# A change to a kernel

A Trainium2 kernel in raw Bass. Each change is traced through the code before it is run; then its result is given, and at the end why.

## The inputs

From the reference program:

~~~python
D_MODEL = 1024
BATCH = 1
SEQ = 256
DEPTH = 2
N_MIXERS = 2
N_HEADS = 16
HEAD_DIM = D_MODEL // N_HEADS
BLOCK_Q = 128
POOL_WINDOWS = (2, 4, 8, 16)
N_POOL_GROUPS = len(POOL_WINDOWS)
POOL_GROUP = D_MODEL // N_POOL_GROUPS
D_FF = 2816
PLE_DIM = 256
EPS = 1e-6
CHUNK = 64
Q_BLOCK = 128
ROPE_THETA = 10000.0
LN_EPS = 1e-5
RMS_EPS = 1e-6
DN_ALPHA = (2 * DEPTH) ** 0.25
DN_BETA = (8 * DEPTH) ** -0.25
N_MLA = (DEPTH + 1) // 2
N_DSA = DEPTH // 2
MLA_HEADS = 8
MLA_NOPE = 128
MLA_ROPE = 64
MLA_V = 128
MLA_Q_RANK = 384
MLA_KV_RANK = 256
MLA_IN = MLA_Q_RANK + MLA_KV_RANK + MLA_ROPE
DSA_HEADS = 8
DSA_HEAD_DIM = D_MODEL // DSA_HEADS
IDX_HEADS = 8
IDX_DIM = 64
DSA_TOPK_MAX = 256
DSA_HD = DSA_HEADS * DSA_HEAD_DIM
DSA_IN = 3 * DSA_HD + IDX_HEADS * IDX_DIM + IDX_DIM + IDX_HEADS
PEER_HEADS = 8
PEER_NKEYS = 128
PEER_EXPERTS = PEER_NKEYS * PEER_NKEYS
PEER_QDIM = 256
PEER_TOPK = 16
PEER_TOK_BLOCK = 128
_drawn_inputs = setup_inputs
def setup_inputs(seed=0):
    out = dict(first_inputs(seed))
    for name, value in second_inputs(seed + 1).items():
        if name != "x":
            out[name + "_2"] = value
    return out
def setup_inputs(seed=0):
    import zlib
    import numpy as np
    out = dict(_drawn_inputs(seed))
    spreads = {}
    factors = {'q_norm': 3.008,
     'k_norm': 3.19,
     'norm_ple': 3.528,
     'mla_q_norm_2': 8.0,
     'mla_kv_norm_2': 8.0}
    for name, (base, spread) in spreads.items():
        noise = np.random.default_rng([zlib.crc32(name.encode()), seed]).standard_normal(out[name].shape)
        drawn = base * np.exp(spread * noise) if base else spread * noise
        out[name] = __import__('jax').numpy.asarray(drawn.astype(out[name].dtype))
    for name, factor in factors.items():
        out[name] = (out[name] * factor).astype(out[name].dtype)
    return out
~~~

## The kernel

This version passes the check below. Parts that the changes do not touch are left out, as marked.

~~~python
import numpy as np
from contextlib import ExitStack, contextmanager
import concourse.bass as bass
from concourse import mybir
F32 = mybir.dt.float32
F32R = mybir.dt.float32r
U32 = mybir.dt.uint32
ALU = mybir.AluOpType
ACT = mybir.ActivationFunctionType
AX_X = mybir.AxisListType.X
P = 128
D = 1024
T = 256
TB = T // P
KD = D // P
# ... lines 16 to 41 left out
ARENA = NK * T
# ... lines 43 to 46 left out
A_FFN = 24576
# ... lines 48 to 96 left out
Q_EARLY = 5
class Tally:
    def __init__(self, eng, start=()):
        self.eng, self.at, self.step, self.i = eng, dict(start), {}, None
    def value(self, sem):
        v = self.at.get(sem.name, 0)
        return v if self.i is None else v + self.step.get(sem.name, 0) * self.i
    def after(self, sem, n=1):
        self.at[sem.name] = self.at.get(sem.name, 0) + n
        return self.value(sem)
    skip = after
    @contextmanager
    def loop(self, turns, steps):
        base = dict(self.at)
        self.step = {s.name: n for s, n in steps}
        with self.eng.Fori(0, turns) as i:
            self.i = i
            yield i
        for name in set(self.at) | set(self.step):
            grew = self.at.get(name, 0) - base.get(name, 0)
            assert grew == self.step.get(name, 0), (name, grew, self.step.get(name, 0))
            self.at[name] = base.get(name, 0) + grew * turns
        self.i, self.step = None, {}
def program(nc, stream, x_in_dram, consts, stickc, poolc, scalec, ropec, lnc, subkeys, out):
    with ExitStack() as ctx:
        base = -(-nc.sbuf_base // 32) * 32
        hots_at = base + 4 * ARENA
        raw_at = hots_at + 4 * 2 * KD * T
        arena = ctx.enter_context(nc.sbuf_tensor("arena", [P, ARENA], F32))
        first_hot = ctx.enter_context(nc.sbuf_tensor("first_hot", [P, HOT, 4, NK], F32))
        second_hot = ctx.enter_context(nc.sbuf_tensor("second_hot", [P, HOT, 4, NK], F32))
# ... lines 128 to 135 stand in the diff
        def sb(name, shape, dt=F32):
            return ctx.enter_context(nc.sbuf_tensor(name, shape, dt))
        def sem(name):
            return ctx.enter_context(nc.semaphore(name))
        x = sb("x", [P, TB, D])
        w_hi = sb("w_hi", [P, SPLIT, UNIT], F32R)
        cst = sb("cst", [P, N_CONST])
        zero = sb("zero", [1, P], F32R)
        small = sb("small", [P, 96])
        stats = sb("stats", [P, 48])
        pad = sb("pad", [P, 2048])
        hot = sb("hot", [P, 4, T])
        rank = sb("rank", [P, 112])
        rank_u = sb("rank_u", [P, 80], U32)
        ps = ctx.enter_context(nc.psum_tensor("ps", [P, 8, 512], F32))
        landed = [sem(f"landed{s}") for s in range(RAW)]
        hi_done = sem("hi_done")
        lo_done = sem("lo_done")
        unit_used = sem("unit_used")
        x_in, consts_in, stick_in, pool_in, rope_in, ln_in, subkeys_in = (
            sem(n) for n in ("x_in", "consts_in", "stick_in", "pool_in", "rope_in", "ln_in", "subkeys_in"))
        act_step = sem("act_step")
        dve_step = sem("dve_step")
        pool_step = sem("pool_step")
        pool_past = sem("pool_past")
        x_ready = sem("x_ready")
        stat_ready = sem("stat_ready")
        mean_ready = sem("mean_ready")
        var_ready = sem("var_ready")
        rstd_ready = sem("rstd_ready")
        rows_ready = sem("rows_ready")
        turned = sem("turned")
        turned_hi = sem("turned_hi")
# ... lines 169 to 174 stand in the diff
        h_lo_ready = sem("h_lo_ready")
        z_done = sem("z_done")
        ln_done = sem("ln_done")
        soft_done = sem("soft_done")
        z_used = sem("z_used")
        stay_ready = sem("stay_ready")
        c_done = sem("c_done")
        c_used = sem("c_used")
        w_exp = sem("w_exp")
        w_ready = sem("w_ready")
        o_done = sem("o_done")
        o_hi = sem("o_hi")
        i_done = sem("i_done")
        relu_done = sem("relu_done")
        relu_used = sem("relu_used")
        s_done = sem("s_done")
        s_used = sem("s_used")
        max_ready = sem("max_ready")
        e_done = sem("e_done")
        p_ready = sem("p_ready")
        p_turned = sem("p_turned")
        p_kept = sem("p_kept")
        scores_done = sem("scores_done")
        work_kept = sem("work_kept")
        scores_taken = sem("scores_taken")
        best_ready = sem("best_ready")
        gates_exp = sem("gates_exp")
        ranks_ready = sem("ranks_ready")
        hot_ready = sem("hot_ready")
        hot1_done = sem("hot1_done")
        hot2_done = sem("hot2_done")
        hot3_done = sem("hot3_done")
        gates_done = sem("gates_done")
        gates_used = sem("gates_used")
        eh_hi = sem("eh_hi")
        eh_ready = sem("eh_ready")
        out_done = sem("out_done")
        relay_in = [sem(f"relay_in{s}") for s in range(RELAY_IN)]
        relay_out = [sem(f"relay_out{s}") for s in range(RELAY_OUT)]
        relay_turned = sem("relay_turned")
        query_kept = sem("query_kept")
        score_kept = sem("score_kept")
        index_ready = sem("index_ready")
        row_in = [sem(f"row_in{s}") for s in range(ROW_RING)]
        up_copied = [sem(f"up_copied{s}") for s in range(2)]
        dot_done = sem("dot_done")
        gelu_done = sem("gelu_done")
        weight_ready = sem("weight_ready")
        diag_ready = sem("diag_ready")
        up_used = sem("up_used")
        ident = cst[:, IDENT:IDENT + P]
        iota = cst[:, IOTA:IOTA + P]
        def area(at, n):
            return arena[:, at:at + n]
        def tok(at, n):
            return area(at, TB * n).rearrange("p (b n) -> p b n", b=TB)
        def blk(at, n, w=T):
            return area(at, n * w).rearrange("p (k t) -> p k t", k=n)
        def acc(s, n=D):
            return ps[:, 4 * s:4 * s + 4, :].rearrange("p (b h) c -> p b (h c)", b=TB)[:, :, 0:n]
        diag, sq = tok(A_XN, P), tok(A_SQ, D)
        xT = blk(A_XN, KD)
# ... lines 237 to 242 stand in the diff
        ln_g, ln_b = pad[:, 0:D], pad[:, D:2 * D]
        N_PAIRS = HEADS // 2
        near = pad[:, 0:HOT * 4 * NK].rearrange("p (s n) -> p s n", n=NK)
        both_rows = nc.dram_tensor("both_rows", [NK * NK, 2 * D], F32)
        index = area(E_INDEX, PICKS).bitcast(U32)
        dots, gelus, gates, weights = (hot[:, n, :] for n in range(4))
        diags, row = blk(E_DIAG, DIAG_RING, NK), blk(E_ROWS, ROW_RING, 2 * D)
        def item_units(n):
            u = Q_EARLY + n
            return [] if n % 2 or u >= 2 * H2 else [v for v in (u, u + 1) if v < 2 * H2]
        block = ctx.enter_context(nc.Block())
        @block.sync
        def _(sp):
            sp.dma_start(x[:, :, :], x_in_dram.rearrange("(b p) d -> p b d", b=TB)).then_inc(x_in, 16)
            for u in range(RAW):
                sp.dma_start(raw[:, u, :], stream[u]).then_inc(landed[u], 16)
            with sp.Fori(1, -(-N_MAIN // RAW)) as i:
                for s in range(RAW):
                    sp.wait_ge(unit_used, i * RAW + (s - RAW + 1))
                    sp.dma_start(raw[:, s, :], stream[i * RAW + s]).then_inc(landed[s], 16)
            sp.wait_ge(x_ready, TB * (4 * DEPTH + 2 * DEPTH))
            sp.dma_start(out.rearrange("(b p) d -> p b d", b=TB), x[:, :, :]).then_inc(out_done, 16)
            sp.wait_ge(out_done, 16)
        @block.gpsimd
        def _(pool):
            t = Tally(pool)
            pool.dma_start(cst[:, :], consts).then_inc(consts_in, 16)
            pool.wait_ge(consts_in, 16)
            def power(src, dst, n):
                pool.wait_ge(var_ready, t.after(var_ready))
                pool.tensor_tensor(small[:, dst:dst + n], small[:, src:src + n],
# ... lines 274 to 318 left out
            def stick_breaking():
                m = area(A_STICKC, PAIR).unsqueeze(1).broadcast_to([P, 2, PAIR])
                soft = blk(A_SOFT, 4, PAIR)
# ... lines 322 to 350 left out
            for i in range(DEPTH):
# ... lines 352 to 380 left out
                with t.loop(T // (4 * HOT) - 1, [(gates_done, HOT), (pool_step, 1), (hot1_done, HOT)]) as n:
# ... lines 382 to 395 left out
        def _(act):
            t = Tally(act, {unit_used.name: -SPLIT})
# ... lines 398 to 401 left out
            def split(n=1):
                for _ in range(n):
                    u = units[0]
                    units[0] += 1
                    act.wait_ge(landed[u % RAW], t.after(landed[u % RAW], 16))
                    free = t.after(unit_used)
                    if u >= SPLIT:
                        act.wait_ge(unit_used, free)
                    act.activation(w_hi[:, u % SPLIT, :], raw[:, u % RAW, :], ACT.Copy).then_inc(hi_done, 1)
            def unit_steps(n):
                return [(landed[s], 16 * n // RAW) for s in range(RAW)] + [(unit_used, n)]
# ... lines 413 to 422 left out
            def turned_high(gain=None, banks=4):
                for b in range(banks):
                    act.wait_ge(turned, t.after(turned))
                    if gain is None:
                        ins = act.activation(act_hi[:, 2 * b:2 * b + 2, :], ps[:, 4 + b, :], ACT.Copy)
                    else:
                        for k in (2 * b, 2 * b + 1):
                            ins = act.activation(act_hi[:, k, :], ps[:, 4 + b, (k % 2) * T:(k % 2) * T + T],
                                                 ACT.Copy, scale=cst[:, gain + k:gain + k + 1])
                    ins.then_inc(turned_hi, 1)
            def turned_ln(n):
                for b in range(4):
                    act.wait_ge(turned, t.after(turned))
                    for k in (2 * b, 2 * b + 1):
                        g = G_LN + 2 * KD * n + k
                        ins = act.activation(xT[:, k, :], ps[:, 4 + b, (k % 2) * T:(k % 2) * T + T], ACT.Identity,
                                             scale=cst[:, g:g + 1], bias=cst[:, g + KD:g + KD + 1])
                    step(ins)
                    act.activation(act_hi[:, 2 * b:2 * b + 2, :], xT[:, 2 * b:2 * b + 2, :],
                                   ACT.Copy).then_inc(turned_hi, 1)
            def keep_turned(dst, banks, gain=1.0):
                for n, b in enumerate(banks):
                    act.wait_ge(turned, t.after(turned))
                    act.activation(dst[:, 512 * n:512 * n + 512], ps[:, b, :], ACT.Copy,
                                   scale=gain).then_inc(turned_kept, 1)
            def product_done():
                act.wait_ge(unit_used, t.value(unit_used))
            def keep_acc(dst, s, n=D, func=ACT.Copy):
                product_done()
                for b in range(TB):
                    ins = act.activation(dst[:, b, :], acc(s, n)[:, b, :], func)
                ins.then_inc(acc_kept, 1)
            def norm(g, pending=0, first=False):
                squares(pending, first)
                turned_high(G_NORM + KD * g)
# ... lines 458 to 470 stand in the diff
            def stick_breaking():
                ln = blk(A_LN, 8, PAIR)
                for first in range(0, N_PAIRS, STICK_GROUP):
                    group = range(first, first + STICK_GROUP)
                    for p in group:
                        act.wait_ge(z_done, t.after(z_done))
                        m = ln[:, 2 * (p % 4):2 * (p % 4) + 2, :]
                        step(act.activation(m, ps[:, 2 + 2 * (p % 3):4 + 2 * (p % 3), 0:PAIR], ACT.Abs))
                        ins = act.activation(m, m, ACT.Exp, scale=-1.0)
                    step(ins)
                    for p in group:
                        m = ln[:, 2 * (p % 4):2 * (p % 4) + 2, :]
                        act.activation(m, m, ACT.Ln, bias=cst[:, ONE:ONE + 1]).then_inc(ln_done, 1)
                for p in range(N_PAIRS + 1):
                    if p < N_PAIRS:
                        act.wait_ge(c_used, t.after(c_used))
                        w = logw[:, 2 * p:2 * p + 2, :]
                        act.activation(w, w, ACT.Exp).then_inc(w_exp, 1)
                    if p >= 1:
                        heads_high(p - 1, 4 + (p - 1) % 4)
            def heads_high(k, bank):
                act.wait_ge(o_done, t.after(o_done))
                act.activation(act_hi[:, k, :], ps[:, bank, 0:T], ACT.Copy).then_inc(o_hi, 1)
            def attention(sm_at, pt_at):
                sm, pT = blk(sm_at, H2, PAIR), blk(pt_at, H2, PAIR)
                for n in range(H2 + 2):
                    if n < H2:
                        act.wait_ge(max_ready, t.after(max_ready))
                        for b, (lo, hi) in enumerate(((0, P), (P, PAIR))):
                            ins = act.activation(sm[:, n, lo:hi], sm[:, n, lo:hi], ACT.Exp,
                                                 bias=stats[:, 2 * n + b:2 * n + b + 1],
                                                 accum_out=stats[:, 16 + 2 * n + b:17 + 2 * n + b])
                        ins.then_inc(e_done, 1)
                    if 1 <= n <= H2:
                        act.wait_ge(p_turned, t.after(p_turned))
                        act.activation(pT[:, n - 1, :], ps[:, 4 + (n - 1) % 2, 0:PAIR], ACT.Copy).then_inc(p_kept, 1)
# ... lines 507 to 514 left out
            def gathered():
                used = t.value(unit_used)
                def keep_query(u):
                    act.wait_ge(unit_used, used + u + 1)
                    act.activation(area(E_Q + T * u, T), ps[:, 4 + u % 2, 0:T],
                                   ACT.Copy).then_inc(query_kept, 1)
                def keep_scores(h):
                    act.wait_ge(scores_done, t.after(scores_done))
                    act.activation(area(E_S + 512 * h, 512), ps[:, 6 + h % 2, :], ACT.Copy).then_inc(score_kept, 1)
# ... lines 524 to 532 left out
                def diagonals(g):
                    act.wait_ge(weight_ready, g + 1)
                    for p in range(GROUP * g, GROUP * g + GROUP):
                        if p >= DIAG_RING:
                            act.wait_ge(up_used, p - DIAG_RING + 1)
                        act.activation(diags[:, p % DIAG_RING, :], ident, ACT.Copy,
# ... lines 539 to 597 left out
            for i in range(DEPTH):
# ... lines 599 to 602 left out
                if i == 0:
# ... lines 604 to 606 left out
                    for b in range(TB):
                        ins = act.activation(c_tok[:, b, :], acc(0, 704)[:, b, :], ACT.Copy)
# ... lines 609 to 615 left out
                    for b in range(3):
                        act.wait_ge(turned, t.after(turned))
                        for k in range(2 * b, min(2 * b + 2, 5)):
                            ins = act.activation(act_hi[:, k, :], ps[:, 4 + b, (k % 2) * T:(k % 2) * T + T],
                                                 ACT.Copy, scale=cst[:, G_MLA + k:G_MLA + k + 1])
                        if b == 2:
                            ins = act.activation(area(M_KRT, T), ps[:, 6, T:2 * T], ACT.Copy)
# ... lines 623 to 625 left out
                    for b in range(TB):
                        ins = act.activation(tok(M_QR, 512)[:, b, :], ps[:, b, :], ACT.Copy)
# ... lines 628 to 630 left out
                    for b in range(4):
                        ins = act.activation(area(A_QT + 512 * b, 512), ps[:, 4 + b, :], ACT.Copy)
# ... lines 633 to 635 left out
                    for b in range(4):
                        ins = act.activation(area(A_KT + 512 * b, 512), ps[:, b, :], ACT.Copy)
# ... lines 638 to 642 left out
                else:
                    relu = blk(S_RELU, 2, PAIR)
# ... lines 645 to 656 left out
                    act.activation(area(S_KIT, T), ps[:, 2, 0:T], ACT.Copy).then_inc(turned_kept, 1)
# ... lines 658 to 678 left out
                for n in range(2 * H2):
                    act.wait_ge(unit_used, t.value(unit_used) + 1)
                    act.activation(area(E_Q + T * n, T), ps[:, 4 + n % 4, 0:T], ACT.Copy).then_inc(work_kept, 1)
                    split()
                for r in range(8):
                    act.wait_ge(scores_done, t.after(scores_done))
                    act.activation(area(E_S + 512 * r, 512), ps[:, 4 + r % 4, :], ACT.Copy).then_inc(work_kept, 1)
                def activate(c, j):
                    act.wait_ge(unit_used, t.value(unit_used) + 1)
# ... lines 688 to 691 left out
                with t.loop(NK // turn, [(scores_taken, PAIRS)] + unit_steps(turn)) as n:
# ... lines 693 to 703 left out
                act.activation(hot[:, 0:2, :].rearrange("p a t -> p (a t)"), ps[:, 4, :], ACT.Copy).then_inc(hot_ready, 1)
                act.wait_ge(turned, t.after(turned))
                act.activation(hot[:, 2, :], ps[:, 5, 0:T], ACT.Copy).then_inc(hot_ready, 1)
                act.activation(hot[:, 3, :], ps[:, 5, 0:T], ACT.Copy, scale=-1.0).then_inc(hot_ready, 1)
# ... lines 708 to 725 left out
                with t.loop(T // (4 * HOT) - 1, [(gates_done, HOT), (act_step, HOT), (hot3_done, HOT)]) as n:
# ... lines 727 to 737 left out
                def chunk_high(c, j):
                    act.activation(act_hi[:, j, :], keep[:, bass.ds(c, 1), :].rearrange("p a t -> p (a t)"),
                                   ACT.Copy).then_inc(eh_hi, 1)
                for j in range(RING):
                    chunk_high(j, j)
                with t.loop(NK // TURN, unit_steps(TURN)) as n:
# ... lines 744 to 752 left out
        def _(dve):
# ... lines 754 to 759 left out
            def split(n=1):
                for _ in range(n):
                    u = units[0]
                    units[0] += 1
                    dve.wait_ge(hi_done, t.after(hi_done))
                    dve.tensor_tensor(w_lo[:, u % RAW, :], raw[:, u % RAW, :],
                                      w_hi[:, u % SPLIT, :].bitcast(F32), ALU.subtract).then_inc(lo_done, 1)
            def product_done(pending=0):
                dve.wait_ge(unit_used, t.at[hi_done.name] + pending - SPLIT)
            def variance(b, at, eps):
                dve.wait_ge(stat_ready, t.after(stat_ready))
                dve.tensor_scalar(small[:, b:b + 1], small[:, at + b:at + b + 1], 1.0 / D, eps, ALU.mult,
                                  ALU.add).then_inc(var_ready, 1)
            def turned_low(gain=None):
                for b in range(4):
                    dve.wait_ge(turned_hi, t.after(turned_hi))
                    if gain is None:
                        ins = dve.tensor_tensor(act_lo[:, 2 * b:2 * b + 2, :].rearrange("p k t -> p (k t)"),
                                                ps[:, 4 + b, :],
                                                act_hi[:, 2 * b:2 * b + 2, :].rearrange("p k t -> p (k t)").bitcast(F32),
# ... lines 780 to 783 left out
                    ins.then_inc(act_ready, 1)
            def low_with_gain(k, src, gain):
                return dve.scalar_tensor_tensor(act_lo[:, k, :], src, cst[:, gain + k:gain + k + 1],
                                                act_hi[:, k, :].bitcast(F32), ALU.mult, ALU.subtract)
            def turned_ln():
                for b in range(4):
                    dve.wait_ge(turned_hi, t.after(turned_hi))
                    dve.tensor_tensor(act_lo[:, 2 * b:2 * b + 2, :], xT[:, 2 * b:2 * b + 2, :],
                                      act_hi[:, 2 * b:2 * b + 2, :].bitcast(F32), ALU.subtract).then_inc(act_ready, 1)
            def norm(g, pending=0, late=0):
                for b in range(TB):
                    variance(b, 8, EPS)
                    if b == 0 and pending == 1:
                        split()
                    dve.wait_ge(rstd_ready, t.after(rstd_ready))
                    dve.tensor_scalar(diag[:, b, :], ident, small[:, 16 + b:17 + b], None,
                                      ALU.mult).then_inc(rows_ready, 1)
                    if b < pending and pending > 1:
                        split()
                split(max(0, pending - TB) + late)
                turned_low(G_NORM + KD * g)
            def ffn():
                def relay(n):
                    dve.wait_ge(relay_in[n % RELAY_IN], 16 * (n // RELAY_IN + 1))
                    if n >= RELAY_OUT:
                        dve.wait_ge(relay_out[n % RELAY_OUT], 64 * (n // RELAY_OUT))
                    dve.transpose(area(A_RELAY_OUT + UNIT * (n % RELAY_OUT), UNIT)
                                  .rearrange("p (c k s) -> p c k s", c=4, k=KD),
                                  area(A_RELAY_IN + UNIT * (n % RELAY_IN), UNIT)
                                  .rearrange("p (k c r) -> p c k r", k=KD, c=4)).then_inc(relay_turned, 1)
                def relays(c):
                    for _ in range(RELAY_PLAN[c]):
# ... lines 816 to 825 stand in the diff
                    split(units_after)
                chunk(0)
                relays(0)
                for c in range(1, FC - 1):
                    chunk(c % 2)
                    relays(c)
                chunk(1, 1)
                product_done(1)
                for b in range(TB):
                    dve.scalar_tensor_tensor(x[:, b, :], acc(0)[:, b, :], 0.5, x[:, b, :], ALU.mult,
                                             ALU.add).then_inc(x_ready, 1)
            def head_norm(rows, scale, eps):
                dve.wait_ge(acc_kept, t.after(acc_kept))
                flat = rows.rearrange("p b n -> p (b n)")
                sqf = sq.rearrange("p b n -> p (b n)")
                step(dve.tensor_tensor(sqf, flat, flat, ALU.mult))
                split()
                step(dve.tensor_reduce(small[:, 32:64], sqf.rearrange("p (h d) -> p h d", d=HD), AX_X, ALU.add))
                dve.tensor_scalar(small[:, 32:64], small[:, 32:64], scale, eps, ALU.mult,
                                  ALU.add).then_inc(var_ready, 1)
                split(4)
                dve.wait_ge(rstd_ready, t.after(rstd_ready))
                heads = flat.rearrange("p (h d) -> p h d", d=HD)
                dve.tensor_tensor(heads, heads, small[:, 64:96].unsqueeze(2).broadcast_to([P, 32, HD]),
                                  ALU.mult).then_inc(rows_ready, 1)
                split(KD - 5)
            def heads_low(k, bank):
                dve.wait_ge(o_hi, t.after(o_hi))
                dve.tensor_tensor(act_lo[:, k, :], ps[:, bank, 0:T], act_hi[:, k, :].bitcast(F32),
                                  ALU.subtract).then_inc(act_ready, 1)
            def stick_breaking():
                ln, soft = blk(A_LN, 8, PAIR), blk(A_SOFT, 4, PAIR)
# ... lines 858 to 862 left out
                for p in range(N_PAIRS):
# ... lines 864 to 868 left out
                    dve.scalar_tensor_tensor(soft[:, s, :], z, 0.0, ln[:, r, :], ALU.max,
                                             ALU.add).then_inc(soft_done, 1)
# ... lines 871 to 878 left out
            def rope(dst, src, ra, rb, at, half):
# ... lines 880 to 889 left out
                dve.tensor_tensor(dst[:, :, :, 0:half], a1, b1, ALU.subtract)
                return dve.tensor_tensor(dst[:, :, :, half:2 * half], a2, b2, ALU.add)
# ... lines 892 to 894 left out
            def attention(sm_at, mask, scale):
                sm = blk(sm_at, H2, PAIR)
                parts = ((0, P), (P, PAIR))
                for n in range(H2 + 3):
                    if n < H2:
                        dve.wait_ge(s_done, t.after(s_done))
                        ins = dve.scalar_tensor_tensor(sm[:, n, :], ps[:, n % 4, 0:PAIR], scale, mask,
                                                       ALU.mult, ALU.add)
# ... lines 903 to 918 left out
            def layer_norm(rows=False):
# ... lines 920 to 923 left out
                for b in range(TB):
                    step(dve.scalar_tensor_tensor(x[:, b, :], x[:, b, :], ALPHA, acc(0)[:, b, :], ALU.mult,
                                                  ALU.add, accum_out=small[:, 8 + b:9 + b]))
# ... lines 927 to 929 left out
                for b in range(TB):
# ... lines 931 to 934 left out
                    dve.tensor_scalar(x[:, b, :], x[:, b, :], small[:, 12 + b:13 + b], small[:, 16 + b:17 + b],
                                      ALU.add, ALU.mult).then_inc(rows_ready, 1)
            def finish_x():
                dve.wait_ge(ln_in, t.after(ln_in, 16))
                for b in range(TB):
                    xb = x[:, b, :]
                    step(dve.tensor_tensor(xb, xb, ln_g, ALU.mult))
                    dve.tensor_tensor(xb, xb, ln_b, ALU.add).then_inc(x_ready, 1)
            step(dve.memset(zero[:, :].bitcast(F32), 0.0))
            dve.wait_ge(consts_in, 16)
            for i in range(DEPTH):
# ... lines 946 to 948 left out
                if i == 0:
# ... lines 950 to 956 left out
                    for b in range(TB):
                        dve.tensor_tensor(x[:, b, :], acc(0)[:, b, :], x[:, b, :], ALU.add).then_inc(x_ready, 1)
                else:
# ... lines 960 to 964 left out
                    for b in range(TB):
                        step(dve.tensor_tensor(sq[:, b, :], acc(0)[:, b, :], area(A_SCALE, D), ALU.mult))
                        dve.tensor_tensor(x[:, b, :], sq[:, b, :], x[:, b, :], ALU.add).then_inc(x_ready, 1)
# ... lines 968 to 973 left out
                for b in range(TB):
                    step(dve.tensor_tensor(sq[:, b, :], acc(1)[:, b, :], sigma[:, b, :], ALU.mult))
                    dve.tensor_tensor(x[:, b, :], sq[:, b, :], x[:, b, :], ALU.add).then_inc(x_ready, 1)
            split(3)
            for i in range(DEPTH):
# ... lines 979 to 983 left out
                if i == 0:
# ... lines 985 to 995 left out
                    dve.tensor_scalar(small[:, 0:2], small[:, 8:10], 1.0 / Q_RANK, EPS, ALU.mult, ALU.add)
                    dve.tensor_scalar(small[:, 2:4], small[:, 10:12], 1.0 / KV_RANK, EPS, ALU.mult,
                                      ALU.add).then_inc(var_ready, 1)
# ... lines 999 to 1018 left out
                else:
# ... lines 1020 to 1036 left out
                    relu, score = blk(S_RELU, 2, PAIR), area(S_IDX, PAIR)
                    def index_score(heads):
                        for h in heads:
                            dve.wait_ge(relu_done, t.after(relu_done))
                            for b, (lo, hi) in enumerate(((0, P), (P, PAIR))):
# ... lines 1042 to 1045 left out
                                else:
                                    ins = dve.scalar_tensor_tensor(score[:, lo:hi], r, w, score[:, lo:hi],
                                                                   ALU.mult, ALU.add)
# ... lines 1049 to 1056 left out
                    step(dve.tensor_tensor(work, score, area(S_ROPE + 128, PAIR), ALU.add))
# ... lines 1058 to 1103 left out
                def second8_at(n):
# ... lines 1105 to 1108 left out
                    step(dve.tensor_tensor(grid(ca), col16(val[:, 0:16]), row16(val[:, 16:32]), ALU.add))
# ... lines 1110 to 1121 left out
                def decode(n):
# ... lines 1123 to 1128 left out
                    step(dve.tensor_reduce(pad[:, X_I1:X_I1 + 2 * T].rearrange("p (f t) -> p f t", f=2)
                                           [:, :, bass.ds(n * K16, K16)],
                                           eq.rearrange("p (f k) a -> p f k a", f=2), AX_X, ALU.add))
                def rows_gathered():
# ... lines 1133 to 1154 left out
                    def decode(n):
# ... lines 1156 to 1162 left out
                        step(dve.tensor_reduce(key.rearrange("p (f k) -> p f k", f=2),
                                               eq.rearrange("p (f k) a -> p f k a", f=2), AX_X, ALU.add))
                        dve.scalar_tensor_tensor(index[:, K16 * n:K16 * n + K16], key[:, K16:2 * K16], float(NK),
                                                 key[:, 0:K16], ALU.mult, ALU.add).then_inc(index_ready, 1)
# ... lines 1167 to 1219 left out
                with t.loop(NK // (PAIRS * SPREAD), [(hi_done, PAIRS * SPREAD), (scores_taken, PAIRS),
# ... lines 1221 to 1234 left out
                step(dve.tensor_reduce(small[:, 48:64], g3, AX_X, ALU.add))
# ... lines 1236 to 1256 left out
                with t.loop(T // (4 * HOT) - 1, [(gates_done, HOT)]) as n:
# ... lines 1258 to 1263 left out
                def chunk_low(c, j):
                    dve.wait_ge(eh_hi, t.after(eh_hi))
                    dve.tensor_tensor(act_lo[:, j, :], keep[:, bass.ds(c, 1), :].rearrange("p a t -> p (a t)"),
                                      act_hi[:, j, :].bitcast(F32), ALU.subtract).then_inc(eh_ready, 1)
                for j in range(RING):
                    chunk_low(j, j)
                with t.loop(NK // TURN, [(hi_done, TURN), (eh_hi, TURN)]) as n:
# ... lines 1271 to 1280 left out
        def _(pe):
# ... lines 1282 to 1287 left out
            def mm3(dst, lhs, rhs, first, last, **kw):
                pe.matmul(dst, lhs[0], rhs[0], start=first, stop=False, **kw)
                pe.matmul(dst, lhs[0], rhs[1], start=False, stop=False, **kw)
                return pe.matmul(dst, lhs[1], rhs[0], start=False, stop=last, **kw)
            def w(s, lo, n):
                return w_hi[:, s % SPLIT, lo:lo + n], w_lo[:, s % RAW, lo:lo + n]
            def a(k, lo=0, n=T):
                return act_hi[:, k, lo:lo + n], act_lo[:, k, lo:lo + n]
            def rows(set_, n_units, n=D, fresh=True, at=0, then={}):
                for k in range(n_units):
                    if fresh and k % 2 == 0:
                        pe.wait_ge(act_ready, t.after(act_ready))
                    s = unit()
                    for b in range(TB):
                        lhs = a(at + k, P * b, P)
                        for lo in range(0, n, 512):
                            m = min(512, n - lo)
                            ins = mm3(ps[:, 4 * set_ + 2 * b + lo // 512, 0:m], lhs, w(s, lo, m), k == 0,
                                      k == n_units - 1)
                    ins.then_inc(unit_used, 1)
                    if k in then:
                        then[k]()
            def turn(blocks, bank):
                for n, src in enumerate(blocks):
                    for b in range(TB):
                        ins = pe.transpose(ps[:, bank, T * n + P * b:T * n + P * b + P], src[:, b, :], ident)
                ins.then_inc(turned, 1)
            def turn_rows(src, banks):
                for n, bank in enumerate(banks):
                    turn([src[:, :, P * k:P * k + P] for k in (2 * n, 2 * n + 1)], bank)
            def turn_x(product=False):
                for b in range(TB):
                    pe.wait_ge(rows_ready, t.after(rows_ready))
                    for k in range(KD):
                        dst = ps[:, 4 + k // 2, T * (k % 2) + P * b:T * (k % 2) + P * b + P]
                        src = x[:, b, P * k:P * k + P]
                        if product:
                            ins = pe.matmul(dst, src, diag[:, b, :], start=True, stop=True)
                        else:
                            ins = pe.transpose(dst, src, ident)
                        if b == TB - 1 and k % 2:
                            ins.then_inc(turned, 1)
            def norm():
                turn_x(True)
            def open_acc():
                for b in range(4):
# ... lines 1334 to 1349 stand in the diff
                    for b in range(TB):
                        lhs = h_hi[:, s, P * b:P * b + P], h_lo[:, s, P * b:P * b + P]
                        for half in range(2):
                            ins = mm3(ps[:, 2 * b + half, :], lhs, w(slot, 512 * half, 512), False, last,
                                      skip_group_check=True)
                    ins.then_inc(unit_used, 1)
                gate_up(0, True)
                open_acc()
                with t.loop(5, [(lo_done, 12), (h_lo_ready, 4)]):
                    for j in range(4):
                        gate_up((j + 1) % 2)
                        down(j % 2)
                gate_up(1)
                down(0)
                down(1, True)
            def stick_breaking():
                mask_tri = area(A_STICKC + PAIR, P)
                ones = area(A_STICKC + PAIR + P, P)
                pe.wait_ge(turned_kept, t.after(turned_kept, 8))
                pe.wait_ge(stick_in, 16)
                def scores(p):
                    if p >= 3:
                        pe.wait_ge(z_used, t.after(z_used))
                    for h in range(2):
                        z, r = ps[:, 2 + 2 * (p % 3) + h, :], slice(64 * h, 64 * h + 64)
                        pe.matmul(z[:, 0:T], kT[r, p, 0:P], qT[r, p, 0:T], start=True, stop=True)
                        ins = pe.matmul(z[:, T:PAIR], kT[r, p, P:T], qT[r, p, P:T], start=True, stop=True)
                    ins.then_inc(z_done, 1)
                for p in range(3):
                    scores(p)
                for p in range(N_PAIRS):
                    if p + 3 < N_PAIRS:
# ... lines 1382 to 1403 left out
            def attention(sm_at, pt_at, terms):
                sm, pT = blk(sm_at, H2, PAIR), blk(pt_at, H2, PAIR)
# ... lines 1406 to 1441 left out
            for i in range(DEPTH):
# ... lines 1443 to 1445 left out
                if i == 0:
                    rows(0, KD)
                    rows(1, KD, fresh=False)
                    pe.wait_ge(acc_kept, t.after(acc_kept))
                    rows(0, KD, fresh=False)
# ... lines 1451 to 1457 left out
                    rows(0, KD, fresh=False)
                else:
# ... lines 1460 to 1463 left out
                    for bank in range(4):
                        for n in range(2):
                            c = slice(P * (2 * bank + n), P * (2 * bank + n) + P)
                            dst = ps[:, 4 + bank, T * n:T * n + T]
                            pe.matmul(dst, q_tok[:, 0, c], mats[:, bank, 0, :], start=True, stop=False)
                            ins = pe.matmul(dst[:, P:T], q_tok[:, 1, c], mats[:, bank, 1, P:T], start=False,
# ... lines 1470 to 1473 left out
                    for b in range(TB):
                        for g in range(4):
                            dst = ps[:, 2 * b + g // 2, T * (g % 2):T * (g % 2) + T]
                            mm3(dst, a(2 * g, P * b, P), w(s0, T * g, T), True, False)
                            ins = mm3(dst, a(2 * g + 1, P * b, P), w(s1, T * g, T), False, True)
                    ins.then_inc(unit_used, 2)
# ... lines 1480 to 1484 left out
                for n, s in enumerate((s0, s1)):
                    for b in range(TB):
                        lhs = w(sp_, T * n + P * b, P)
                        for half in range(2):
                            ins = mm3(ps[:, 4 + 2 * b + half, :], lhs, w(s, 512 * half, 512), n == 0, n == 1)
                ins.then_inc(unit_used, 3)
                t.skip(acc_kept)
            t.skip(x_ready, TB * (4 * DEPTH - 1))
            for i in range(DEPTH):
# ... lines 1494 to 1498 left out
                if i == 0:
# ... lines 1500 to 1507 left out
                    for b in range(TB):
                        mm3(ps[:, b, :], a(0, P * b, P), w(s, 0, 512), True, False)
                        ins = mm3(ps[:, b, :], a(1, P * b, P), w(s, 512, 512), False, False)
                    ins.then_inc(unit_used, 1)
                    s = unit()
                    for b in range(TB):
                        ins = mm3(ps[:, b, :], a(2, P * b, P), w(s, 0, 512), False, True)
                    ins.then_inc(unit_used, 1)
                    def head_features(first_bank, depth, at):
                        for n in range(H2 * depth):
                            if n % 8 == 0:
                                if n:
                                    ins.then_inc(unit_used, 1)
                                s = unit()
                            h, r = divmod(n, depth)
                            ins = mm3(ps[:, first_bank + h // 2, T * (h % 2):T * (h % 2) + T],
                                      w(s, P * (n % 8), P), a(at + r), r == 0, r == depth - 1)
                        ins.then_inc(unit_used, 1)
# ... lines 1526 to 1529 left out
                    rows(1, 2, fresh=False, at=3)
# ... lines 1531 to 1535 left out
                    qrT, krT = blk(M_QRT, 4), area(M_KRT, T)
# ... lines 1537 to 1540 left out
                else:
                    qiT, kiT = blk(S_IT, 4), area(S_KIT, T)
# ... lines 1543 to 1560 left out
                    rows(1, KD, fresh=False, then={3: turn_indexer})
                    pe.wait_ge(turned_kept, t.after(turned_kept, 3))
                    rows(0, KD, fresh=False, then={3: first_logits, 5: lambda: logits(range(4, H2))})
                    pe.wait_ge(relu_done, t.after(relu_done, 4))
                    rows(1, KD, fresh=False)
# ... lines 1566 to 1573 left out
                rows(0, KD, fresh=False)
                turn_x()
                def expert_features(bank, fresh=False):
                    s = unit()
                    for k in range(KD):
                        if fresh and k % 2 == 0:
                            pe.wait_ge(act_ready, t.after(act_ready))
                        ins = mm3(ps[:, 4 + bank, 0:T], w(s, P * k, P), a(k), k == 0, k == KD - 1)
                    ins.then_inc(unit_used, 1)
                def rows_gathered():
                    queries, keys = blk(E_Q, 16), blk(E_SK, 16, NK)
                    def query(u):
# ... lines 1586 to 1588 left out
                        for k in range(KD):
                            if u == 0 and k % 2 == 0:
                                pe.wait_ge(act_ready, t.after(act_ready))
                            ins = mm3(ps[:, 4 + u % 2, 0:T], w(s, P * k, P), a(k), k == 0,
                                      k == KD - 1)
                        ins.then_inc(unit_used, 1)
# ... lines 1595 to 1640 left out
                queries, keys = blk(E_Q, 16), blk(E_SK, 16, NK)
# ... lines 1642 to 1649 left out
                with t.loop(NK // TURN, [(lo_done, TURN), (work_kept, TURN)]):
# ... lines 1651 to 1671 left out
                with t.loop(T // (4 * HOT) - 1, [(hot1_done, HOT), (hot2_done, HOT), (hot3_done, HOT),
# ... lines 1673 to 1678 left out
                def expert_down(j, last=False):
                    pe.wait_ge(eh_ready, t.after(eh_ready))
                    s = unit()
                    for b in range(TB):
                        for half in range(2):
                            ins = mm3(ps[:, 2 * b + half, :], a(j, P * b, P), w(s, 512 * half, 512), False, last,
                                      skip_group_check=True)
                    ins.then_inc(unit_used, 1)
                with t.loop(NK // TURN, [(lo_done, TURN), (eh_ready, TURN)]):
# ... lines 1688 to 1822 left out
~~~

## The check

Each version is built for the chip and then run in the instruction-level simulator with its race detector on. The run must end, and the outputs must be finite and agree with the reference within bounds. A version can fail by a data race, a semaphore race, a deadlock, NaN or inf, wrong values, a read of memory that it has not written, or a refusal by the build. The simulator fills memory that was never written with NaN and refuses most reads of bytes that still belong to an earlier tile.

## Change 1, to the kernel above

~~~diff
--- before.py
+++ after.py
@@ -128,8 +128,8 @@
         raw = ctx.enter_context(nc.sbuf_tensor("raw", [P, RAW, UNIT], F32))
         def in_place(name, shape, offset):
             return nc.alloc_sbuf_tensor_at(name, shape, F32R, offset=offset)
-        act_hi = in_place("act_hi", [P, KD, T], hots_at)
-        act_lo = in_place("act_lo", [P, KD, T], hots_at + 4 * KD * T)
+        act_both = in_place("act_both", [P, 2, KD, T], hots_at)
+        act_hi, act_lo = act_both[:, 0], act_both[:, 1]
         w_lo = in_place("w_lo", [P, RAW, UNIT], raw_at)
         h_hi = in_place("h_hi", [P, 2, T], base + 4 * (A_FFN + 4 * T))
         h_lo = in_place("h_lo", [P, 2, T], base + 4 * (A_FFN + 6 * T))
@@ -169,6 +169,8 @@
         act_ready = sem("act_ready")
         turned_kept = sem("turned_kept")
         acc_kept = sem("acc_kept")
+        low_kept = sem("low_kept")
+        sum_ready = sem("sum_ready")
         silu_done = sem("silu_done")
         h_ready = sem("h_ready")
         h_hi_ready = sem("h_hi_ready")
@@ -237,6 +239,7 @@
         q_tok, k_tok, v_tok = tok(A_Q, D), tok(A_K, D), tok(A_V, D)
         qT, kT = blk(A_QT, KD), blk(A_KT, KD)
         silu, prod = blk(A_FFN, 2), blk(A_FFN + 2 * T, 2)
+        gate_up_sum, gate_up_low = blk(A_FFN + 8 * T, 2, 2 * T), blk(A_FFN + 12 * T, 2, 2 * T)
         keep = arena[:, :].rearrange("p (c t) -> p c t", t=T)
         stay, logw = blk(A_STAY, HEADS, PAIR), blk(A_LOGW, HEADS, PAIR)
         sigma = tok(A_Q, D)
@@ -458,13 +461,16 @@
             def ffn():
                 def chunk(s, units_after=1):
                     act.wait_ge(unit_used, t.value(unit_used) + units_after)
-                    act.activation(silu[:, s, :], ps[:, 4 + s, 0:T], ACT.Silu).then_inc(silu_done, 1)
+                    act.activation(gate_up_low[:, s, :].rearrange("p (n t) -> p n t", n=2),
+                                   ps[:, 4 + 2 * s:6 + 2 * s, T:2 * T], ACT.Copy).then_inc(low_kept, 1)
+                    act.wait_ge(sum_ready, t.after(sum_ready))
+                    act.activation(silu[:, s, :], gate_up_sum[:, s, 0:T], ACT.Silu).then_inc(silu_done, 1)
                     split()
                     act.wait_ge(h_ready, t.after(h_ready))
                     act.activation(h_hi[:, s, :], prod[:, s, :], ACT.Copy).then_inc(h_hi_ready, 1)
                     split(2)
                 chunk(0, 2)
-                with t.loop(5, [(h_ready, 4)] + unit_steps(12)):
+                with t.loop(5, [(h_ready, 4), (sum_ready, 4)] + unit_steps(12)):
                     for j in range(4):
                         chunk((j + 1) % 2)
                 chunk(1)
@@ -816,10 +822,15 @@
                         relay(relayed[0])
                         relayed[0] += 1
                 def chunk(s, units_after=2):
+                    dve.wait_ge(low_kept, t.after(low_kept))
+                    dve.tensor_tensor(gate_up_sum[:, s, :].rearrange("p (n t) -> p n t", n=2),
+                                      ps[:, 4 + 2 * s:6 + 2 * s, 0:T],
+                                      gate_up_low[:, s, :].rearrange("p (n t) -> p n t", n=2),
+                                      ALU.add).then_inc(sum_ready, 1)
+                    split()
                     dve.wait_ge(silu_done, t.after(silu_done))
-                    dve.tensor_tensor(prod[:, s, :], silu[:, s, :], ps[:, 4 + s, T:2 * T],
+                    dve.tensor_tensor(prod[:, s, :], silu[:, s, :], gate_up_sum[:, s, T:2 * T],
                                       ALU.mult).then_inc(h_ready, 1)
-                    split()
                     dve.wait_ge(h_hi_ready, t.after(h_hi_ready))
                     dve.tensor_tensor(h_lo[:, s, :], prod[:, s, :], h_hi[:, s, :].bitcast(F32),
                                       ALU.subtract).then_inc(h_lo_ready, 1)
@@ -1334,16 +1345,20 @@
                     pe.matmul(ps[:, b, :], zero[0:1, :], zero[0:1, :].unsqueeze(1).broadcast_to([1, 4, P]),
                               start=True, stop=False, skip_group_check=True)
             def ffn():
-                def features(dst, fresh=False):
+                def features(bank, fresh=False):
                     s = unit()
                     for k in range(KD):
                         if fresh and k % 2 == 0:
                             pe.wait_ge(act_ready, t.after(act_ready))
-                        ins = mm3(dst, w(s, P * k, P), a(k), k == 0, k == KD - 1)
+                        high, low = w(s, P * k, P)
+                        pe.matmul(ps[:, bank, :], high, act_both[:, :, k, :], start=k == 0, stop=k == KD - 1,
+                                  skip_group_check=True)
+                        ins = pe.matmul(ps[:, bank, T:2 * T], low, act_hi[:, k, :], start=False, stop=k == KD - 1,
+                                        skip_group_check=True)
                     return ins
                 def gate_up(s, fresh=False):
-                    features(ps[:, 4 + s, 0:T], fresh).then_inc(unit_used, 1)
-                    features(ps[:, 4 + s, T:2 * T]).then_inc(unit_used, 1)
+                    features(4 + 2 * s, fresh).then_inc(unit_used, 1)
+                    features(5 + 2 * s).then_inc(unit_used, 1)
                 def down(s, last=False):
                     pe.wait_ge(h_lo_ready, t.after(h_lo_ready))
                     slot = unit()
~~~

### Trace

1. The hunks in order.
- Allocation: `act_both` [P,2,8,256] F32R at `hots_at`, with `act_hi`/`act_lo` now its two halves.
- Semaphores: adds `low_kept` and `sum_ready`.
- Views: `gate_up_sum` at arena word A_FFN+8T, `gate_up_low` at A_FFN+12T, each [P,2,512].
- Scalar `chunk`: copies columns T:2T of banks 4+2s and 5+2s, waits for `sum_ready`, applies Silu from `gate_up_sum`. The loop steps gain `(sum_ready, 4)`.
- Vector `chunk`: waits for `low_kept`, adds, increments `sum_ready`. One `split()` moves ahead of the `silu_done` wait, and the product reads `gate_up_sum[:, s, T:2T]`.
- PE `features`: one 512-column matmul of high weights against both activation halves, then one 256-column matmul of low weights into T:2T. Banks go from 4+s to 4+2s and 5+2s.

2. Allocation. `act_hi` took 4·8·256 = 8192 bytes at `hots_at`, and `act_lo` the next 8192. `act_both` takes 2·8·256·4 = 16384 bytes from the same base. Index 0 lands on the old `act_hi` and index 1 on the old `act_lo`. Slices such as `act_hi[:, 2 * b:2 * b + 2, :]` keep shape and address. Every byte reached through `act_both` is written through those views.

3. Arithmetic. Does the split sum equal `mm3`? At each k, `high` times `act_both[:, :, k, :]` puts high·hi in 0:256 and high·lo in 256:512. `low` times `act_hi[:, k, :]` adds to 256:512. The two halves together give hi·hi + hi·lo + lo·hi, which are the three products of `mm3`.

4. Accumulation flags. At k=0 the first matmul has start=True over all 512 columns, one 2 KiB bank, so every column is overwritten and its bit set. The second has start=False and adds to T:2T. For k=1..7 both add. At k=7 the wide matmul has stop=True and one more write follows. The Trainium skill's PSUM page says last_mm behaves as flag 0, and both calls carry `skip_group_check=True`. No second group opens in that bank, since gate and up now have one bank each.

5. Legality. The moving operand has 2·256 = 512 columns, the stated limit, on dim-0 partitions. The output is exactly one bank. The vector add has one PSUM input and one SBUF input, and both 3-D shapes are [P,2,256]. The scalar copy reads two banks as [P,2,256], as `ps[:, 2 + 2 * (p % 3):4 + 2 * (p % 3), 0:PAIR]` does elsewhere. All outputs are 4-byte and in SBUF.

6. First trip on PE. Could the wide read meet an unwritten `act_lo`? At k=0, 2, 4, 6 `pe.wait_ge(act_ready, ...)` stands before the matmuls. Each increment comes from `turned_low` after both k of the pair, and `turned_low` itself waited for `turned_hi`. Pair b of both halves is therefore ready. Bank 4 is written after the first of these, when its turned contents have been read. Bank 5 is written after all four. Banks 6 and 7, new to this phase, are first written by `gate_up(1)`, also after all four.

7. Unit counts. Relative to the phase, chunk 0 uses units 0,1. Chunk c uses 3c-1 and 3c, and `down` of chunk c-1 uses 3c+1. The scalar engine splits 3 per chunk, so its base is 3c plus the count by which it leads SPLIT at entry. Is that lead at least 0? The entry lines are left out, but the passing vector chunk read the up half after `silu_done` alone, which is only ordered if the scalar wait covered both units. With lead 0, chunk 0 waits for 2, chunk 1 for 4 and chunk 21 for 64 (units 0..63, with up at 63). The new scalar copy from both banks is covered.

8. The moved `split()`. Could it need a high split that the scalar engine makes only after `h_ready`? Vector splits total 21·3 + 2 = 65, followed by `product_done(1)`. That must wait for exactly 66 units: fewer would miss the last `down`, and more would await units of a later product. So the vector count at entry is SPLIT and it does not lead. Its first split in chunk c needs the scalar engine's first split of chunk c, which stands after Silu and before the `h_ready` wait. Silu needs only `sum_ready`, which the vector engine increments before this split. That split's `unit_used` wait is 3c+1 at lead 0, already met. No cycle forms.

9. New handshake at chunk boundaries. Scalar in chunk c+1 waits for `sum_ready` c+2. Vector reaches that add after chunk c's `split(2)` and the relays. The `split(2)` needs scalar's `split(2)` of chunk c, which precedes scalar's chunk c+1. The printed scalar `chunk` issues no relay work, so relays do not depend on it there. The pool's relay lines are left out. In the loop `sum_ready` grows by 4 per turn and steps state 4, so the Tally assertion holds: after chunk 0 the value is 1, turn 0 waits for 2..5, turn 4 for 18..21, and the tail for 22. Vector runs unrolled: 1 + 20 + 1 = 22 increments.

10. Bank reuse. Does chunk 2's gate overwrite banks 4,5 while chunk 0 is being read? PE runs `down(0)` first, which waits for `h_lo_ready`. That follows `h_hi_ready`, `h_ready`, `silu_done` and `sum_ready`, so both the scalar copy and the vector add have completed. Chunk 1 uses banks 6,7, disjoint from 4,5 and from accumulator banks 0..3. Scalar and vector reads of one pair are separated by `low_kept`. In the tail, `down(1, True)` waits for chunk 21's last low half, so later users of banks 6,7 follow those reads.

11. SBUF reuse. `gate_up_low[s]` is rewritten two chunks later, after scalar waited for the add's `sum_ready`. `gate_up_sum[s]` is rewritten after vector waited for `silu_done` and, for its own product, after `h_hi_ready`, which follows `h_ready`. Vector's read of its own sum needs more than queue order: `silu_done` follows scalar's `sum_ready` wait, so the add is complete. `silu[s]` is rewritten after `h_ready` of the previous use.

12. Arena room. A_FFN is 24576. Old views end at 24576+2048 = 26624, the sum at 27648, the low buffer at 28672. With `ARENA = NK * T` and 128 keys the end is 32768, so both are in bounds. Do relay buffers or prefetched constants occupy 26624..28672 during this phase? `A_RELAY_IN`, `A_RELAY_OUT` and the other offsets are left out, so this remains open, with no printed line showing an overlap.

13. Semaphore count grows by two; the printed list stays well below 256.

14. Weighing. No printed line gives a fault. The riskiest new access is the arena range 26624..28672, whose neighbours are unseen. Among visible ones it is the read of four banks in two pairs, closed by `pe.wait_ge(h_lo_ready, ...)` before the pair is rewritten. The moved `split()` is closed by scalar's split standing ahead of its `h_ready` wait. The forecast is a pass, with a data race over arena words as the main residual risk.

Verdict before the run: it passes the check (chance of passing: 80 in 100).

### Result

The version passed the check. It also gave the right result on a Trainium2 chip.

## Why change 1 passed

A near version read memory that it had not written, or went out of bounds:

~~~text
RuntimeError: Attempt to read data for sbuf tensor act_both_51 (id: 12) accessed memory that's potentially conflicting with
  - act_hi_49 (line 130, 
~~~

From that version to this one:

~~~diff
--- before.py
+++ after.py
@@ -129,7 +129,6 @@
         def in_place(name, shape, offset):
             return nc.alloc_sbuf_tensor_at(name, shape, F32R, offset=offset)
-        act_hi = in_place("act_hi", [P, KD, T], hots_at)
-        act_lo = in_place("act_lo", [P, KD, T], hots_at + 4 * KD * T)
         act_both = in_place("act_both", [P, 2, KD, T], hots_at)
+        act_hi, act_lo = act_both[:, 0], act_both[:, 1]
         w_lo = in_place("w_lo", [P, RAW, UNIT], raw_at)
         h_hi = in_place("h_hi", [P, 2, T], base + 4 * (A_FFN + 4 * T))
~~~

The place where it could most easily have broken is the name under which the wide matmul reads its operand. `pe.matmul(ps[:, bank, :], high, act_both[:, :, k, :], ...)` takes both halves through `act_both`, while the Scalar and Vector engines write them as `act_hi` and `act_lo`.

`act_hi, act_lo = act_both[:, 0], act_both[:, 1]` keeps it right. There is one tensor of 2·8·256·4 = 16384 bytes per partition, and the two names are views of it.

In the near version, `act_hi` and `act_lo` had their own `alloc_sbuf_tensor_at` calls of 8192 bytes each, at `hots_at` and at `hots_at + 4 * KD * T`. `act_both` was a third allocation over the same bytes. The message reports a read of `act_both_51` in memory "potentially conflicting with" `act_hi_49`. The printed text is cut off after that name, so `act_lo` as a further entry is likely but not shown.

The rule comes from the message and the task's checker description: most reads through one tensor are refused where the bytes belong to another. Addresses are equal in both versions, so the refusal is likely the checker's alone. The near version on a chip is not run.

The handshake also holds: `low_kept`, then `sum_ready`, then `silu_done`, with `h_lo_ready` before a bank pair is rewritten.

The trace in hindsight. The forecast was right. Step 2 decided it: "Every byte reached through `act_both` is written through those views" is exactly what the near version lacked. Step 14 nevertheless named arena words 26624..28672 as the riskiest access and left the operand's name out.

The recounts hold: 66 units, 65 Vector splits, 22 `sum_ready` increments and waits reaching 22.

Step 12 left open whether relay buffers or constants use those arena words; the pass settles that for this checker, and the right result on the chip agrees. Steps 7 and 8 inferred the entry leads from the passing code's waits because the entry lines are left out. Step 6 used partly hidden `turned_low` lines, and step 12 took 128 for `NK`.

To carry over. When a change reads two neighbouring in-place buffers through one wider tensor, check that the writers' names are views of that same tensor and not separate allocations at equal addresses, since this simulator refuses most such reads.
